# A change to a kernel

A Trainium2 kernel in Tile. Each change is traced through the code before it is run; then its result is given, and at the end why.

## The inputs

From the reference program:

~~~python
D_MODEL = 1024
BATCH = 1
SEQ = 1024
DEPTH = 1
MLA_HEADS = 8
QK_NOPE = 64
QK_ROPE = 32
V_DIM = 64
Q_LORA = 384
KV_LORA = 256
ROPE_BASE = 10000.0
Q_BLOCK = 128
MLA_OUT = MLA_HEADS * V_DIM
RWKV_HEADS = 8
RWKV_HEAD = 64
RWKV_DIM = RWKV_HEADS * RWKV_HEAD
DECAY_LORA = 64
AAA_LORA = 64
GATE_LORA = 128
LNX_EPS = 64e-5
N_DIR = 2
N_BRANCH = 2
MLA_IN = Q_LORA + KV_LORA + QK_ROPE
RWKV_IN = 3 * RWKV_DIM + N_DIR * DECAY_LORA + N_DIR * AAA_LORA + GATE_LORA
GATE_IN = N_BRANCH * D_MODEL
IN_DIM = MLA_IN + RWKV_IN + GATE_IN
N_GROUPS = 4
EXPERTS_PER_GROUP = 8
N_EXPERTS = N_GROUPS * EXPERTS_PER_GROUP
TOP_K = 2
D_EXPERT = 256
MOE_BLOCK = 128
NORM_EPS = 1e-6
DEPTH_2 = 2
N_MIXERS = 2
HEAD_DIM = 64
N_Q_HEADS = D_MODEL // HEAD_DIM
N_KV_HEADS = N_Q_HEADS // 4
GQA_GROUP = N_Q_HEADS // N_KV_HEADS
WINDOW = 128
BLOCK = 128
ROT_DIM = HEAD_DIM // 4
ROPE_THETA = 500000.0
LRU_WIDTH = D_MODEL
LRU_BLOCKS = 4
LRU_BLOCK_W = LRU_WIDTH // LRU_BLOCKS
CONV_WIDTH = 4
def setup_inputs(seed=0):
    out = dict(first_inputs(seed))
    for name, value in second_inputs(seed + 1).items():
        if name != "x":
            out[name + "_2"] = value
    return out
def setup_inputs(seed=0):
    import zlib
    import numpy as np
    out = dict(_drawn_inputs(seed))
    spreads = {}
    factors = {'q_norm_g': 8.0,
     'kv_norm_g': 8.0,
     'k_k': 62.824,
     'lnx_g': 29.592,
     'lnx_b': 29.685,
     'gate_b': 8.0,
     'router_group_b': 23.763,
     'router_expert_b': 27.484,
     'attn_sink_2': 64.0,
     'lru_b_rgate_2': 56.771,
     'lru_b_igate_2': 33.373,
     'w_up': 3.797,
     'a0': 4.512,
     'k_a': 6.872,
     'r_k': 3.189,
     'norm_ffn_g': 6.366}
    for name, (base, spread) in spreads.items():
        noise = np.random.default_rng([zlib.crc32(name.encode()), seed]).standard_normal(out[name].shape)
        drawn = base * np.exp(spread * noise) if base else spread * noise
        out[name] = __import__('jax').numpy.asarray(drawn.astype(out[name].dtype))
    for name, factor in factors.items():
        out[name] = (out[name] * factor).astype(out[name].dtype)
    return out
~~~

## The kernel

This version passes the check below. Parts that the changes do not touch are left out, as marked.

~~~python
from contextlib import ExitStack
import numpy as np
import concourse.bass as bass
import concourse.tile as tile
from concourse import mybir
F32 = mybir.dt.float32
F32R = mybir.dt.float32r
BF16 = mybir.dt.bfloat16
I32 = mybir.dt.int32
AF = mybir.ActivationFunctionType
OP = mybir.AluOpType
AX = mybir.AxisListType
T = 1024
D = 1024
KD = D // 128
NPAIR = 4
CH = 64
# ... lines 18 to 72 left out
def _vectors(i):
    cols, o = [], 0
    def add(name, a):
# ... lines 76 to 79 left out
        cols.append(a)
# ... lines 81 to 92 left out
def arrays(i):
# ... lines 94 to 101 left out
    order = list(range(1536, 1920))
    for p in range(4):
        for s in range(3):
            order += [512 * s + 128 * p + c for c in range(128)]
    idx = [RW0 + c for c in order] + list(range(640))
# ... lines 107 to 121 left out
    for h in range(8):
        n, r, w = wq[:, h, :64], wq[:, h, 64:], wq[:, h, sw]
        hq.append(np.concatenate([r, w, n] if h % 2 else [n, r, w], 1))
# ... lines 125 to 164 left out
    a["w13"] = _chunks(np.concatenate([i["w1"][0], i["w3"][0]], 2))
    a["w2"] = np.ascontiguousarray(i["w2"][0].reshape(32, 2, 128, 1024).transpose(0, 2, 1, 3)).reshape(32, 128, 2048)
    return a
class Prog:
    def __init__(self, tc, A):
        self.tc, self.nc, self.A = tc, tc.nc, A
    def consts(self, pool, temp):
        nc = self.nc
        tiles = []
        for p, n in ((temp, "cstb"), (pool, "cst")):
            t = p.tile([128, self.A[n].shape[1]], F32, name=n)
            nc.sync.dma_start(t, self.A[n])
            tiles.append(t)
# ... lines 178 to 214 left out
    def v(self, name, j=None):
        o, n = VOFF[name]
        if j is None:
            return self.vec[:, o:o + n]
        return self.vec[:, o + j:o + j + 1]
    def split(self, hi, lo, src):
        return self.nc.scalar.activation(hi, src, AF.Copy), self.nc.vector.tensor_sub(lo, src, hi.bitcast(F32))
# ... lines 222 to 233 left out
    def mm3(self, ps, lh, ll, rh, rl, first, last):
        t = self.nc.tensor
        t.matmul(ps, lh, rh, start=first, stop=False)
        t.matmul(ps, lh, rl, start=False, stop=False)
        t.matmul(ps, ll, rh, start=False, stop=last)
    def order(self, later, first):
        self.tc.add_manual_dep(later.ins, first.ins.name, mybir.DependencyInfo(
            mybir.DependencyClass.NoSync, mybir.DependencyReason.DATA), reason="one accumulation at a time")
# ... lines 242 to 264 left out
def s1(P, hpool, wpool, psum, dbg=None):
    nc, A = P.nc, P.A
# ... lines 267 to 281 left out
def z_tile(P, spool, psum, hT, m, use):
    nc = P.nc
    hh, hl = hT
    raw = spool.tile([128, KD, 128], F32, name="w_raw", bufs=1)
    nc.sync.dma_start(raw, P.A["w_in"][m].rearrange("p (k c) -> p k c", c=128))
    wh = spool.tile([128, KD, 128], F32R, name="w_hi")
    wl = spool.tile([128, KD, 128], F32R, name="w_lo")
    P.split(wh, wl, raw)
# ... lines 290 to 295 left out
def phase_a(P, zpool, spool, psum, hT, after=lambda j: None):
# ... lines 297 to 310 left out
    for m in range(37):
# ... lines 312 to 323 left out
        elif m < 20:
# ... lines 325 to 337 left out
            src = pt[:, 0:16].rearrange("p (b o) -> p b o", o=2)[:, :, 0]
            if j in (0, 3):
                nc.vector.tensor_copy(P.sms[:, w], src)
            else:
                nc.vector.tensor_add(P.sms[:, w], P.sms[:, w], src)
# ... lines 343 to 367 left out
class Rwkv:
    def __init__(self, P, pool, big, tmp, pc):
        self.P, self.pool, self.big, self.tmp, self.pc = P, pool, big, tmp, pc
# ... lines 371 to 379 left out
    def own(self, dram, pool, psw):
# ... lines 381 to 387 left out
        for b in range(4):
            t = pool.tile([128, NH, 128], F32, name=f"bd{b}", bufs=1)
            self.P.nc.gpsimd.memset(t, 0.0)
            self.bd.append(t)
    def ps(self, u=None):
        if not isinstance(u, int):
            return (self.pc if u is None else u).tile([128, 2, 512], F32, name="pc")[:, 0]
# ... lines 395 to 400 left out
    def load(self, name, src, g):
        t = self.t(name)
        self.P.nc.sync.dma_start(t, src[:, HT * g:HT * g + HT])
        return t
# ... lines 405 to 407 left out
    def stats(self, src, scale, u=None):
        P, nc, ps = self.P, self.P.nc, self.ps(u)
        for b in range(4):
            nc.tensor.matmul(ps[:, 2 * b:2 * b + 2], src[:, 128 * b:128 * b + 128], P.c("h2"), start=True, stop=True)
# ... lines 412 to 415 left out
        P, nc, ps = self.P, self.P.nc, self.ps(u)
# ... lines 417 to 422 left out
    def keys(self, p, g):
        P, nc, tmp = self.P, self.P.nc, self.tmp
        k = self.load("k", P.zr[3 * p + 1], g)
# ... lines 426 to 435 left out
        P, nc, ps = self.P, self.P.nc, self.ps(0)
# ... lines 437 to 455 left out
    def gram(self, lb, AR, da, mask, dr):
        P, nc = self.P, self.P.nc
        for g in range(2):
# ... lines 459 to 464 left out
            if mask is None:
# ... lines 466 to 469 left out
    def prep(self, p, d, g):
        P, nc, pool, tmp = self.P, self.P.nc, self.pp, self.pp
# ... lines 472 to 492 left out
        W = self.t("t0")
        nc.scalar.activation(W, cum, AF.Exp, scale=-CDEC)
# ... lines 495 to 497 left out
        k = self.load("k", P.zr[3 * p + 1], tg)
        kn = self.load("nkk", P.kn[p], tg)
# ... lines 500 to 505 left out
        r = self.load("r", P.zr[3 * p], tg)
# ... lines 507 to 521 left out
        v = self.load("v", P.zr[3 * p + 2], tg)
# ... lines 523 to 537 left out
    def inverse(self, p):
        P, nc, pool = self.P, self.P.nc, self.pp
# ... lines 540 to 546 left out
        at = lambda u, h, b: slice(32 * u + 16 * h + 8 * b, 32 * u + 16 * h + 8 * b + 8)
        for u in units:
            for h, b in part:
                nc.sync.dma_start(Ld[at(u, h, b)], L[u, rows(h, b), :, 32 * b:32 * b + 32].rearrange("j c t -> c j t"))
# ... lines 551 to 562 left out
        for u in units:
# ... lines 564 to 569 left out
            for x, t in ((0, Xn), (1, XT)):
                for h, b in part:
                    nc.sync.dma_start(t[rows(h, b), :, 32 * b:32 * b + 32], E[at(u, h, b), x].rearrange("c i j -> i c j"))
# ... lines 573 to 584 left out
    def finish(self, p, g, u=None):
        P, nc, tmp = self.P, self.P.nc, self.tmp
        y, y1 = self.load("y0", P.yd[p], g), self.load("y1", P.yd[4 + p], 1 - g)
# ... lines 588 to 600 left out
        ks, k1 = self.load("kds", P.kd[2 * p], g), self.load("kd1", P.kd[2 * p + 1], 1 - g)
        nc.vector.tensor_add(ks, ks, k1[:, ::-1])
        bo = self.load("r", P.zr[3 * p], g)
        v = self.load("v", P.zr[3 * p + 2], g)
        sg = self.load("sgd", P.sgd, g)
# ... lines 606 to 616 left out
def rwkv_chain(P, pool, psum, p):
# ... lines 618 to 621 left out
    def mm(ps, terms):
        last = [None, None]
        n = len(terms(0))
        for x in range(n):
            for u in U2:
                l, r = terms(u)[x]
                for h in range(2):
                    i = nc.tensor.matmul(ps[h2[h], h, 64 * u:64 * u + 64], l[h2[h]], r[h2[h]],
                                         start=(x == 0 and u == 0), stop=(x == n - 1), skip_group_check=True)
                    if last[h] is not None:
                        P.order(i, last[h])
# ... lines 633 to 636 left out
    for c in range(NCH):
# ... lines 638 to 642 left out
        A, Rr = (R[:, :, 128 * o + CH * m:128 * o + CH * m + CH] for m in range(2))
# ... lines 644 to 646 left out
        if S is not None:
# ... lines 648 to 652 left out
        mm(ps, lambda u: ([(A[:, u], S[:, u])] if S is not None else []) + [(LA[:, u], VT[:, u])])
# ... lines 654 to 658 left out
        if c < NCH - 1:
# ... lines 660 to 662 left out
            for h in range(2):
                src = ps[h2[h], h, 0:128].rearrange("p (u t) -> p u t", t=CH)
                if S is None:
                    nc.vector.tensor_copy(Sn[h2[h]], src)
                else:
                    nc.vector.tensor_add(Sn[h2[h]], src, SW[h2[h]])
        ps = pst()
        mm(ps, lambda u: ([(S[:, u], Rr[:, u])] if S is not None else []) + [(VT[:, u], MK[:, u]), (Ut[:, u], MB[:, u])])
# ... lines 671 to 676 left out
def mla(P, dram, pool, psum):
    nc, A = P.nc, P.A
    P.om = [dram.tile([128, T], F32, name=f"om{j}") for j in range(4)]
# ... lines 680 to 707 left out
    def keys(pr):
# ... lines 709 to 722 left out
        for g in range(2):
            ps = psum.tile([128, 4, 128], F32, name="pj", tag="pj")
            for b in range(4):
                bs = slice(128 * (4 * g + b), 128 * (4 * g + b) + 128)
                for k in range(2):
                    i = nc.tensor.matmul(ps[:, b], zk[:, k, bs], wv[:, k], start=(k == 0), stop=(k == 1))
                    if k == 0 and b:
                        P.order(i, last)
# ... lines 731 to 747 left out
    for h in range(8):
# ... lines 749 to 761 left out
            bs = slice(128 * (b % 4), 128 * (b % 4) + 128)
            S = psum.tile([128, 512], F32, name="S", bufs=MS)
            P.mm3(S, qh[:, bs], ql[:, bs], kh[:, s], kl[:, s], True, True)
            nc.vector.reduce_max(m[:, b, q:q + 1], S, axis=AX.X)
            nm = pool.tile([128, 1], F32, name="nm", bufs=4)
            nc.vector.tensor_scalar(nm, m[:, b, q:q + 1], -sc, None, op0=OP.mult)
            p = pool.tile([128, 512], F32, name="p", bufs=3)
            nc.scalar.activation(p, S, AF.Exp, bias=nm, scale=sc, accum_out=rs[:, b, q:q + 1])
            return p
        def flip(p, q):
            pp = psum.tile([128, 4, 128], F32, name="pt", bufs=MT)
            for k in range(4):
                nc.tensor.transpose(pp[:, k], p[:, 128 * k:128 * k + 128], P.c("ident"))
            pt = pool.tile([128, 4, 128], F32, name="pts", bufs=2)
            if q:
                nc.scalar.activation(pt, pp, AF.Copy)
            else:
                nc.vector.tensor_copy(pt, pp)
            return pt
        po = None
        def values(b, q, pt):
            nonlocal po, last
            if q == 0:
                po = psum.tile([128, 2, 64], F32, name="po", tag="pj")
            for k in range(4):
                i = nc.tensor.matmul(po[:, q], pt[:, k], V[:, 4 * q + k, 64 * par:64 * par + 64],
                                     start=(k == 0), stop=(k == 3))
                if q and k == 0:
                    P.order(i, last)
                last = i
            if q:
                nc.vector.tensor_copy(O2[:, b], po)
        last = None
        qq = [None]
        todo = [(b, q) for b in range(8) for q in range(2)]
        ps_, pts = {}, {}
        for n in range(len(todo) + 2):
            if n < len(todo):
                ps_[n] = score(*todo[n])
            if 0 <= n - 1 < len(todo):
                pts[n - 1] = flip(ps_.pop(n - 1), todo[n - 1][1])
            if n >= 2:
                values(*todo[n - 2], pts.pop(n - 2))
            if n == 4:
                nq = queries(h, 1)
            if n == 12 and h < 7:
                if par:
                    Vn = keys(pr + 1)
                nq = queries(h + 1, 0)
        mm = pool.tile([128, 8, 1], F32, name="mm", bufs=2)
        nc.vector.tensor_max(mm[:, :, 0], m[:, :, 0], m[:, :, 1])
        nc.vector.tensor_sub(m, m, mm.to_broadcast([128, 8, 2]))
        nc.scalar.activation(m, m, AF.Exp, scale=sc)
        nc.vector.tensor_mul(rs, rs, m)
        nc.vector.tensor_add(mm[:, :, 0], rs[:, :, 0], rs[:, :, 1])
        nc.vector.reciprocal(mm, mm)
        nc.vector.tensor_mul(m, m, mm.to_broadcast([128, 8, 2]))
        nc.vector.tensor_mul(O2, O2, m[:, :, :, None].to_broadcast([128, 8, 2, 64]))
        nc.vector.tensor_add(O[:, :, 64 * par:64 * par + 64], O2[:, :, 0], O2[:, :, 1])
        if par:
            for g in range(2):
                pp = psum.tile([128, 4, 128], F32, name="pj", tag="pj")
                for k in range(4):
                    nc.tensor.transpose(pp[:, k], O[:, 4 * g + k], P.c("ident"))
                ot = pool.tile([128, 512], F32, name="ot", bufs=1)
                nc.scalar.activation(ot, pp.rearrange("p a t -> p (a t)"), AF.Copy)
# ... lines 828 to 847 stand in the diff
        return tuple(t.rearrange("p (n c) -> p n c", n=n) for t in (hi, lo))
    def hold(self, free, n, act, dve):
        self.late = [()] * free + [(act, dve)] * n
def branch_out(P, W, pools, pb, psum, src, done):
    nc, A = P.nc, P.A
    opool, gpool, pool = pools
    for q in range(2):
        s = slice(512 * q, 512 * q + 512)
        oh = opool.tile([128, 8, 512], F32R, name="oh")
        ol = opool.tile([128, 8, 512], F32R, name="ol")
        for j in range(8):
            o = opool.tile([128, 512], F32, name="oraw", bufs=3)
            nc.sync.dma_start(o, src[j][:, s])
            P.split(oh[:, j], ol[:, j], o)
        mh = pool.tile([128, 8, 512], F32R, name="mh")
        ml = pool.tile([128, 8, 512], F32R, name="ml")
        for m2 in range(4):
            wh, wl = W(A["w_br"][m2], 16)
            for i in range(2):
                m = 2 * m2 + i
                p2 = []
                for br in range(2):
                    ps = pb.tile([128, 512], F32, name=f"br{br}", bufs=1 + br)
                    for k in range(4):
                        kk, x = 4 * br + k, 8 * i + 4 * br + k
                        P.mm3(ps, wh[:, x], wl[:, x], oh[:, kk], ol[:, kk], k == 0, k == 3)
                    p2.append(ps)
                t = []
                for br in range(2):
                    g = gpool.tile([128, 512], F32, name="gate", bufs=6)
                    nc.sync.dma_start(g, P.gt[8 * br + m][:, s])
                    nc.vector.scalar_tensor_tensor(g, g, 1.0, p2[br], op0=OP.add, op1=OP.mult)
                    t.append(g)
                nc.vector.tensor_add(t[0], t[0], t[1])
                nc.scalar.activation(mh[:, m], t[0], AF.Copy, scale=0.5)
                nc.vector.scalar_tensor_tensor(ml[:, m], t[0], 0.5, mh[:, m].bitcast(F32), op0=OP.mult,
                                               op1=OP.subtract)
        xs = []
        for n in range(2):
            w = [W(A["w_out"][2 * n + h], 4) for h in range(2)]
            for b in range(4):
                if n == 0:
                    x = pool.tile([128, D], F32, name="x1", bufs=5)
                    nc.sync.dma_start(x, A["x"][4 * q + b])
                    xs.append(x)
                bs = slice(128 * b, 128 * b + 128)
                ps = psum.tile([128, 512], F32, name="wo", bufs=2)
                for k in range(8):
                    wh, wl = w[k // 4]
                    P.mm3(ps, mh[:, k, bs], ml[:, k, bs], wh[:, k % 4], wl[:, k % 4], k == 0, k == 7)
                x = xs[b][:, 512 * n:512 * n + 512]
                nc.vector.tensor_add(x, x, ps)
                if n == 1:
                    done(4 * q + b, xs[b])
def row_scale(P, pool, x, g, bufs=2):
    nc = P.nc
    ss = pool.tile([128, 1], F32, name="n_ss", bufs=4)
    rs = pool.tile([128, 1], F32, name="n_rs", bufs=4)
    out = pool.tile([128, D], F32, name="n_out", bufs=bufs)
    nc.scalar.activation(out, x, AF.Square, accum_out=ss)
    nc.vector.tensor_scalar(ss, ss, 1.0 / D, 1e-6, op0=OP.mult, op1=OP.add)
    P.rsqrt1(pool, rs, ss)
    nc.vector.scalar_tensor_tensor(out, x, rs, g, op0=OP.mult, op1=OP.mult)
    return out
def transpose_rows(P, psum, x, dst):
    for g in range(2):
# ... lines 914 to 917 left out
class Moe1:
    def __init__(self, P, dram, keep, pool, psum):
        nc, A = P.nc, P.A
        self.P, self.pool, self.psum = P, pool, psum
# ... lines 922 to 936 left out
        P, nc = self.P, self.P.nc
# ... lines 938 to 946 left out
    def first(self, x, m, n, name):
        nc, sm = self.P.nc, self.sm
        oh = sm.tile([128, 8, n], F32, name=name)
        io = self.P.c("iota32")[:, None, 0:n].to_broadcast([128, 8, n])
        bc = lambda a: a[:, :, None].to_broadcast([128, 8, n])
        ix = sm.tile([128, 8], F32, name=name + "_ix")
        nc.vector.tensor_tensor(oh, x, bc(m), op=OP.is_lt)
        nc.vector.scalar_tensor_tensor(oh, oh, 64.0, io, op0=OP.mult, op1=OP.add)
        nc.vector.tensor_reduce(ix, oh, axis=AX.X, op=OP.min)
        nc.vector.tensor_tensor(oh, io, bc(ix), op=OP.is_equal)
        return oh
    def route(self, sm):
        P, nc, self.sm = self.P, self.P.nc, sm
# ... lines 960 to 964 left out
        goh = self.first(lgg, gm, 4, "goh")
# ... lines 966 to 976 left out
        oh0 = self.first(sel, m0, 8, "oh0")
        nc.vector.scalar_tensor_tensor(sel, oh0, -1e30, sel, op0=OP.mult, op1=OP.add)
        nc.vector.reduce_max(m1, sel, axis=AX.X)
        oh1 = self.first(sel, m1, 8, "oh1")
# ... lines 981 to 1011 left out
        nc.vector.tensor_single_scalar(ci, ci, 7, op=OP.arith_shift_right)
        xb, end = sm.tile([128, 32], F32, name="xb"), sm.tile([128, 32], F32, name="xend")
        nc.vector.tensor_scalar(xb, ci, 0.0, None, op0=OP.max)
        nc.vector.tensor_tensor_scan(end, P.c("one32"), xb, 0.0, op0=OP.mult, op1=OP.add)
        le = sm.tile([128, 16, 32], F32, name="le")
        nc.vector.tensor_tensor(le, end[:, None, :].to_broadcast([128, 16, 32]),
                                P.c("iota32")[:, 0:16, None].to_broadcast([128, 16, 32]), op=OP.is_le)
        ov = self.keep.tile([128, 2, 16], F32, name="m_ov")
        nc.vector.reduce_sum(ov[:, 0], le, axis=AX.X)
        nc.vector.tensor_mul(le, le, xb[:, None, :].to_broadcast([128, 16, 32]))
        nc.vector.reduce_sum(ov[:, 1], le, axis=AX.X)
        nc.vector.tensor_sub(ov[:, 1], P.c("iota32")[:, 0:16], ov[:, 1])
        nc.vector.tensor_scalar(ov[:, 1], ov[:, 1], 128.0, 128.0, op0=OP.mult, op1=OP.add)
        nc.vector.tensor_scalar(ov[:, 0], ov[:, 0], 31.0, None, op0=OP.min)
        self.ov = ov
        self.oi = self.keep.tile([1, 8], I32, name="m_oi")
        nc.vector.tensor_copy(self.oi, end[0:1, 31:32].to_broadcast([1, 8]))
    def fetch(self, pm, a1):
        P, nc, pool = self.P, self.P.nc, self.pool
        oh = pool.tile([128, 8, 128], BF16, name="m_oh", bufs=2)
        nc.vector.tensor_tensor(oh, P.iota1[:, None, :].to_broadcast([128, 8, 128]),
                                pm[:, :, None].to_broadcast([128, 8, 128]), op=OP.is_equal)
        ps = self.psum.tile([128, 512], F32, name="mi", bufs=1)
        for b in range(8):
            nc.tensor.matmul(ps[:, 0:6], oh[:, b], a1(b), start=(b == 0), stop=(b == 7))
        e = pool.tile([128, 1], F32, name="m_e", bufs=4)
        nc.vector.tensor_scalar(e, ps[:, 0:1], 0.5, 4096.0, op0=OP.is_lt, op1=OP.mult)
        sums = pool.tile([128, 2], F32, name="m_sums", bufs=4)
        nc.vector.reduce_sum(sums, ps[:, 0:6].rearrange("p (a c) -> p a c", c=3), axis=AX.X)
        ix = pool.tile([128, 1], I32, name="m_ix", bufs=4)
        nc.vector.scalar_tensor_tensor(ix, e, -1.0, sums[:, 0:1], op0=OP.add, op1=OP.add)
        xg = pool.tile([128, D], F32, name="m_xg", bufs=2)
        nc.gpsimd.memset(xg, 0.0)
        nc.gpsimd.indirect_dma_start(out=xg, out_offset=None, in_=self.h2,
                                     in_offset=bass.IndirectOffsetOnAxis(ap=ix[:, :1], axis=0),
                                     bounds_check=T - 1, oob_is_err=False)
        return ix, sums[:, 1:2], split_rows(P, pool, self.psum, xg)
    def expert(self, e):
        return self.fetch(self.pb[:, :, e], lambda b: self.a1[:, b, e])
    def hidden(self, xt, w):
        P, nc, pool = self.P, self.P.nc, self.pool
        xh, xl = xt
        ps = self.psum.tile([128, 512], F32, name="g1", bufs=2)
        for k in range(8):
            wh, wl = w[k // 4]
            P.mm3(ps, xh[:, k], xl[:, k], wh[:, k % 4], wl[:, k % 4], k == 0, k == 7)
        hid = pool.tile([128, 256], F32, name="m_hid", bufs=2)
        nc.scalar.activation(hid, ps[:, 0:256], AF.Silu)
        nc.vector.tensor_mul(hid, hid, ps[:, 256:512])
        return hid
    def output(self, hid, w, ix, gate):
        P, nc, pool = self.P, self.P.nc, self.pool
        pt = self.psum.tile([128, 4, 128], F32, name="th", bufs=1)
        for k in range(2):
            nc.tensor.transpose(pt[:, k], hid[:, 128 * k:128 * k + 128], P.c("ident"))
        hh, hl = (pool.tile([128, 2, 128], F32R, name=n, bufs=2) for n in ("m_hh", "m_hl"))
        P.split(hh, hl, pt[:, 0:2])
        wh, wl = w
        y = pool.tile([128, D], F32, name="m_y", bufs=2)
        for n in range(2):
            ps = self.psum.tile([128, 512], F32, name="g2", bufs=2)
            for k in range(2):
                P.mm3(ps, hh[:, k], hl[:, k], wh[:, 2 * k + n], wl[:, 2 * k + n], k == 0, k == 1)
            nc.scalar.activation(y[:, 512 * n:512 * n + 512], ps, AF.Copy, scale=gate)
        nc.gpsimd.indirect_dma_start(out=self.x1, out_offset=bass.IndirectOffsetOnAxis(ap=ix[:, :1], axis=0),
                                     in_=y, in_offset=None, bounds_check=T - 1, oob_is_err=False,
                                     compute_op=OP.add)
    def experts(self, W, dram):
        A = self.P.A
        first = lambda e: [W(A["w13"][e, j], 4) for j in range(2)]
        w, f, h = first(0), {0: self.expert(0)}, {}
        self.overflow(W, dram)
        for e in range(33):
            if e < 32:
                if e:
                    w = first(e)
                if e < 31:
                    f[e + 1] = self.expert(e + 1)
                ix, gate, xt = f.pop(e)
                h[e] = (self.hidden(xt, w), ix, gate)
            if e:
                hid, ix, gate = h.pop(e - 1)
                self.output(hid, W(A["w2"][e - 1], 4), ix, gate)
    def overflow(self, W, dram):
        P, nc, pool, A = self.P, self.P.nc, self.pool, self.P.A
        pmd, a1d = dram.tile([128, 8, 32], F32, name="m_pmd"), dram.tile([128, 8, 32, 6], BF16, name="m_a1d")
        ovd = dram.tile([128, 2, 16], F32, name="m_ovd")
        n = nc.values_load(self.oi[0:1, 0:1], min_val=0, max_val=15)
        with P.tc.For_i(0, n, 1) as j:
            nc.sync.dma_start(pmd, self.pm)
            nc.sync.dma_start(a1d, self.a1)
            nc.sync.dma_start(ovd, self.ov)
            o = pool.tile([128, 2], F32, name="o_ov", bufs=1)
            nc.sync.dma_start(o, ovd[:, 0:2, bass.ds(j, 1)].rearrange("p a o -> p (a o)"))
            oe = pool.tile([1, 8], I32, name="o_e", bufs=1)
            nc.vector.tensor_copy(oe, o[0:1, 0:1].to_broadcast([1, 8]))
            e = nc.values_load(oe[0:1, 0:1], min_val=0, max_val=31)
            pm = pool.tile([128, 8], F32, name="o_pm", bufs=1)
            nc.sync.dma_start(pm, pmd[:, :, bass.ds(e, 1)].rearrange("p b o -> p (b o)"))
            a1 = pool.tile([128, 8, 6], BF16, name="o_a1", bufs=1)
            nc.sync.dma_start(a1, a1d[:, :, bass.ds(e, 1)].rearrange("p b o c -> p b (o c)"))
            pb = pool.tile([128, 8], BF16, name="o_pb", bufs=1)
            nc.vector.tensor_scalar(pb, pm, o[:, 1:2], None, op0=OP.subtract)
            ix, gate, xt = self.fetch(pb, lambda b: a1[:, b])
            one = lambda a: a.rearrange("o p c -> (o p) c")
            w13 = A["w13"].rearrange("e j p c -> j e p c")
            w = [W(one(w13[i][bass.ds(e, 1)]), 4) for i in range(2)]
            hid = self.hidden(xt, w)
            self.output(hid, W(one(A["w2"][bass.ds(e, 1)]), 4), ix, gate)
    def combine(self, b):
        x = self.pool.tile([128, D], F32, name="m_x", bufs=6)
        self.P.nc.sync.dma_start(x, self.x1[128 * b:128 * b + 128])
        return x
def split_rows(P, pool, psum, x):
    xh, xl = (pool.tile([128, 8, 128], F32R, name=n, bufs=2) for n in ("xth", "xtl"))
    transpose_rows(P, psum, x, lambda g, ps: P.split(xh[:, 4 * g:4 * g + 4], xl[:, 4 * g:4 * g + 4], ps))
    return xh, xl
class Norm:
    def __init__(self, P, pool, keep, row):
        self.P, self.pool = P, pool
        self.g, self.b = (keep.tile([128, D], F32, name=f"ln_{n}") for n in "gb")
        for i, t in enumerate((self.g, self.b)):
            P.nc.sync.dma_start(t, P.A["rows"][row + i:row + i + 1].to_broadcast([128, D]))
    def __call__(self, x, out):
        P, nc, pool = self.P, self.P.nc, self.pool
        st = pool.tile([128, 2, 6], F32, name="ln_st", bufs=4)
        mv = pool.tile([128, 2], F32, name="ln_mv", bufs=4)
        for i in range(2):
            nc.vector.bn_stats(st[:, i], x[:, 512 * i:512 * i + 512])
        nc.vector.bn_aggr(mv, st)
        ve = pool.tile([128, 3], F32, name="ln_ve", bufs=4)
        nc.vector.tensor_scalar(ve[:, 0:1], mv[:, 1:2], 1e-5, None, op0=OP.add)
        P.rsqrt1(pool, ve[:, 1:2], ve[:, 0:1])
        nc.vector.scalar_tensor_tensor(ve[:, 2:3], mv[:, 0:1], -1.0, ve[:, 1:2], op0=OP.mult, op1=OP.mult)
        nc.scalar.activation(out, x, AF.Identity, scale=ve[:, 1:2], bias=ve[:, 2:3])
        nc.vector.tensor_mul(out, out, self.g)
        nc.vector.tensor_add(out, out, self.b)
def x_parts(pool):
    return tuple(pool.tile([128, 8, 8, 128], F32R, name=n) for n in ("xTh", "xTl"))
def attention(P, W, pool, psums, xT, xpool, qd):
    nc, A = P.nc, P.A
    pss, psum = psums
    xh, xl = xT
    tab = pool.tile([128, 8, 2, 16], F32, name="a_tab")
    nc.sync.dma_start(tab, A["rope2"])
    sink = pool.tile([128, 16], F32, name="a_sink")
    nc.sync.dma_start(sink, A["sink"].to_broadcast([128, 16]))
    nsink = pool.tile([128, 16], F32, name="a_nsink")
    nc.vector.tensor_scalar(nsink, sink, -1.0, None, op0=OP.mult)
    mask = pool.tile([128, 384], F32, name="a_mask")
    nc.sync.dma_start(mask, A["band"])
    kh, kl = (pool.tile([128, 4, T], F32R, name=n) for n in ("a_kh", "a_kl"))
# ... lines 1164 to 1203 left out
    class Unit:
# ... lines 1205 to 1238 left out
        def values(self, hd, pt):
# ... lines 1240 to 1242 left out
            for k, x in enumerate(self.kb):
                ins = nc.tensor.matmul(self.po[:, hd], pt[:, k], V[:, x, 64 * g:64 * g + 64], start=(k == 0),
                                       stop=(k == len(self.kb) - 1), skip_group_check=True)
                if self.last is not None:
                    P.order(ins, self.last)
# ... lines 1248 to 1261 left out
    for i in range(len(todo) + 5):
# ... lines 1263 to 1267 left out
        if 0 <= i - 1 < len(todo):
            b, n, hd = todo[i - 1]
            pts[i - 1] = unit[b, n].flip(hd, ps.pop(i - 1))
        if 0 <= i - 2 < len(todo):
            b, n, hd = todo[i - 2]
            unit[b, n].values(hd, pts.pop(i - 2))
        if 0 <= i - 5 < len(todo):
            b, n, hd = todo[i - 5]
            if hd == 7:
                unit.pop((b, n)).out()
    return oh, ol
def load_parts(P, xpool, pool, src):
    oh, ol = x_parts(xpool)
    for q in range(2):
        for j in range(8):
            o = pool.tile([128, 4, 128], F32, name="p_o", bufs=3)
            P.nc.sync.dma_start(o, src[j][:, 512 * q:512 * q + 512].rearrange("p (b t) -> p b t", t=128))
# ... lines 1285 to 1298 left out
    P.nc.vector.scalar_tensor_tensor(out, x, ALPHA, ps, op0=OP.mult, op1=OP.add)
class Moe2:
    def __init__(self, P, keep, pool, psum, layer, x, acc):
        nc, A = P.nc, P.A
        self.P, self.pool, self.psum, self.layer, self.x, self.acc = P, pool, psum, layer, x, acc
# ... lines 1304 to 1310 left out
        P, nc, pool = self.P, self.P.nc, self.pool
# ... lines 1312 to 1323 left out
        P, nc = self.P, self.P.nc
# ... lines 1325 to 1388 left out
        return act, nc.vector.scalar_tensor_tensor(self.pm, before(sel), 1.0, sel, op0=OP.add, op1=OP.mult)
    def fetch(self, e):
        P, nc, pool = self.P, self.P.nc, self.pool
# ... lines 1392 to 1397 left out
        ix = pool.tile([128, 1], I32, name="e_ix", bufs=4)
        sums = pool.tile([128, 2], F32, name="e_sums", bufs=4)
        nc.vector.reduce_sum(sums, ps[:, 0:6].rearrange("p (a c) -> p a c", c=3), axis=AX.X)
        nc.vector.tensor_copy(ix, sums[:, 0:1])
        xg = pool.tile([128, D], F32, name="e_xg", bufs=2)
        nc.gpsimd.indirect_dma_start(out=xg, out_offset=None, in_=self.x,
                                     in_offset=bass.IndirectOffsetOnAxis(ap=ix[:, :1], axis=0))
        return ix, sums[:, 1:2], split_rows(P, pool, self.psum, xg)
    def hidden(self, xt, wsrc, W, h):
        P, nc, pool = self.P, self.P.nc, self.pool
        xh, xl = xt
        pp = []
        for part in range(2):
# ... lines 1411 to 1416 left out
            pp.append(ps)
        hid = pool.tile([128, 512], F32, name="e_hid", bufs=2)
        nc.scalar.activation(hid, pp[0], AF.Silu)
        nc.vector.tensor_mul(hid, hid, pp[1])
        return hid
    def flip(self, hid):
        P, nc, pool = self.P, self.P.nc, self.pool
        pt = self.psum.tile([128, 4, 128], F32, name="tr", bufs=2)
        for k in range(4):
            nc.tensor.transpose(pt[:, k], hid[:, 128 * k:128 * k + 128], P.c("ident"))
# ... lines 1427 to 1429 left out
    def output(self, hT, wsrc, W, ix, gate):
        P, nc, pool = self.P, self.P.nc, self.pool
        y = pool.tile([128, D], F32, name="e_y", bufs=2)
        for n in range(2):
            ps = self.psum.tile([128, 512], F32, name="g2", bufs=2)
            for q in range(2):
                wh, wl = W(wsrc[2 * n + q], 4)
                hh, hl = hT[q]
                for k in range(4):
                    P.mm3(ps, hh[:, k], hl[:, k], wh[:, k], wl[:, k], q + k == 0, q + k == 4)
            nc.scalar.activation(y[:, 512 * n:512 * n + 512], ps, AF.Copy, scale=gate)
        nc.gpsimd.indirect_dma_start(out=self.acc, out_offset=bass.IndirectOffsetOnAxis(ap=ix[:, :1], axis=0),
                                     in_=y, in_offset=None, compute_op=OP.add)
    def experts(self, W):
        gu, dn = self.P.A["w_gu"][self.layer], self.P.A["w_dn"][self.layer]
        nxt = self.fetch(0)
        for e in range(16):
            ix, gate, xt = nxt
# ... lines 1448 to 1452 left out
            self.output(hT, dn[e], W, ix, gate)
def lru(P, W, pool, psz, psg, xT, ho):
    nc, A = P.nc, P.A
# ... lines 1456 to 1489 left out
    for n in range(4):
        w = W(A["lru_in"][2 * n], 16)
        xc, ch, cl = [], [], []
        for i in range(2):
# ... lines 1494 to 1506 left out
            xc.append(c)
            ch.append(h)
            cl.append(l)
        wg = W(A["lru_g"][n], 16)
        wi = W(A["lru_in"][2 * n + 1], 16)
        for i in range(2):
            m = 2 * n + i
            gate = []
            av, uv, qv = [], [], []
            for d in range(2):
                v = 8 * d + m
                act = []
                for g in range(2):
                    ps = psg.tile([128, 2, 512], F32, name="lg", bufs=2)
                    for k in range(2):
                        x = ((d * 2 + g) * 2 + k) * 2 + i
                        for q in range(2):
                            s = slice(512 * q, 512 * q + 512)
                            P.mm3(ps[:, q], wg[0][:, x], wg[1][:, x], ch[k][:, s], cl[k][:, s], k == 0, k == 1)
                    o = new("l_ri", 3)
                    nc.scalar.activation(o, ps.rearrange("p q t -> p (q t)"), AF.Tanh,
                                         bias=hb[:, 16 * g + v:16 * g + v + 1], scale=0.5)
                    act.append(o)
                r, ig = act
                a = new("l_a", 2)
                nc.scalar.activation(a, r, AF.Exp, scale=ns[:, v:v + 1], bias=ns[:, v:v + 1])
                nc.scalar.activation(r, r, AF.Tanh, scale=sp[:, v:v + 1], bias=sp[:, v:v + 1])
                a2 = new("l_a2", 2)
                nc.scalar.activation(a2, a, AF.Square)
                nc.vector.scalar_tensor_tensor(a2, a2, 1.0, r, op0=OP.add, op1=OP.mult)
                nc.vector.scalar_tensor_tensor(ig, ig, 1.0, xc[i], op0=OP.add, op1=OP.mult)
                av.append(a)
                qv.append(a2)
                uv.append(ig)
            for d in range(2):
                nc.scalar.activation(qv[d], qv[d], AF.Sqrt)
                e = 0 if d == 0 else T - 1
                nc.vector.memset(qv[d][:, e:e + 1], 1.0)
                nc.vector.scalar_tensor_tensor(uv[d], uv[d], 0.5, qv[d], op0=OP.mult, op1=OP.mult)
                rv = (lambda x: x) if d == 0 else (lambda x: x[:, ::-1])
                nc.vector.tensor_tensor_scan(rv(qv[d]), rv(av[d]), rv(uv[d]), 0.0, op0=OP.mult, op1=OP.add)
            nc.vector.tensor_add(qv[0], qv[0], qv[1])
            ge = new("l_ge", 2)
            nc.scalar.activation(ge, project(wi, i), AF.Gelu_apprx_tanh)
            nc.vector.tensor_mul(qv[0], qv[0], ge)
            nc.sync.dma_start(ho[m], qv[0])
def program(nc, tc, A, out):
    P = Prog(tc, A)
    PS, DR = bass.MemoryType.PSUM, bass.MemoryType.DRAM
    def pools(es):
        return lambda name, bufs=1, **k: es.enter_context(
            tc.tile_pool(name=name, bufs=bufs, reuse_waits="tile", **k))
    with ExitStack() as es:
        pool = pools(es)
        dram = es.enter_context(tc.tile_pool(name="dram", bufs=1, space=DR))
        cp = pool("const")
        orw = [dram.tile([128, T], F32, name=f"orw{j}") for j in range(4)]
        with ExitStack() as e:
            P.consts(cp, pools(e)("constb", side="right"))
            branches(P, dram, orw)
        W = Stream(P, pool("raw", 2), pool("parts", 3))
        with ExitStack() as e:
            p = pools(e)
            mk = p("m1keep")
            with ExitStack() as e2:
                p2 = pools(e2)
                s4, pb, ps = [p2(f"s4{x}") for x in "ogx"], p2("psb", space=PS), p2("ps4", space=PS)
                M = Moe1(P, dram, mk, p2("m1rows"), ps)
# ... lines 1575 to 1581 stand in the diff
                W.less()
            xs = [dram.tile([T, D], F32, name=f"xs{l}") for l in range(2)]
            ao = [dram.tile([128, T], F32, name=f"ao{j}") for j in range(8)]
            xe = ExitStack()
            xp = pools(xe)("xT", side="right")
            xT = x_parts(xp)
            with ExitStack() as e2:
                p2 = pools(e2)
                M.pool, ps = p2("m1c", side="right"), p2("psc", space=PS, side="right")
                nc.sync.dma_start(M.g, A["rows"][1:2].to_broadcast([128, D]))
                for b in range(8):
                    x = row_scale(P, M.pool, M.combine(b), M.g, 4)
                    to_columns(P, ps, x, xT, b, xs[0])
        for layer in range(2):
            src = xs[layer]
            w_o = A["lru_out" if layer else "w_o"]
            xm, acc, yd = (dram.tile([T, D], F32, name=f"{n}{layer}") for n in ("xm", "acc", "yd"))
            rows = lambda t, b: t[128 * b:128 * b + 128]
            with ExitStack() as e:
                p = pools(e)
                if layer == 0:
                    qd = dram.tile([16, 128, 2, 4, 128], F32, name="qd")
                    ap, psq = p("att"), p("psq", space=PS, side="right")
                    o = attention(P, W, ap, (p("pss", space=PS), p("psa", space=PS)), xT, xp, qd)
                    def spill(n, b, ps):
                        s = slice(512 * n, 512 * n + 512)
                        x = ap.tile([128, 512], F32, name="p_xh", bufs=2)
                        nc.sync.dma_start(x, rows(src, b)[:, s])
                        residual(P, x, x, ps)
                        nc.sync.dma_start(rows(yd, b)[:, s], x)
                    project_out(P, W, o, psq, 0, w_o, spill)
                else:
                    lru(P, W, p("lru"), p("psz", space=PS), p("psg", space=PS), xT, ao)
            with ExitStack() as e:
                p = pools(e)
                M = Moe2(P, p("m2keep"), None, None, layer, xm, acc)
                with ExitStack() as e2:
                    p2 = pools(e2)
                    M.pool, M.psum = p2("m2rows"), p2("psr", space=PS)
                    norm = Norm(P, M.pool, M.pool, 2 + 4 * layer)
                    ys = {}
                    def done(b):
                        x = M.pool.tile([128, D], F32, name="ln_o", bufs=2)
                        norm(ys.pop(b), x)
                        M.rows(b, x)
                    def direct(n, b, ps):
                        s = slice(512 * n, 512 * n + 512)
                        if n == 0:
                            ys[b] = M.pool.tile([128, D], F32, name="p_x", bufs=5)
                            nc.sync.dma_start(ys[b], rows(src, b))
                        residual(P, ys[b][:, s], ys[b][:, s], ps)
                        if n:
                            done(b)
                    if layer == 0:
                        for b in range(4):
                            ys[b] = M.pool.tile([128, D], F32, name="p_x", bufs=5)
                            nc.sync.dma_start(ys[b], rows(yd, b))
                            done(b)
                    else:
                        o = load_parts(P, xp, M.pool, ao)
                        project_out(P, W, o, M.psum, 0, w_o, direct)
                    project_out(P, W, o, M.psum, 1, w_o, direct)
# ... lines 1644 to 1650 stand in the diff
                    M.pool, M.psum = p2("m2"), p2("psm2", space=PS)
                    M.experts(W)
                    W.less()
                with ExitStack() as e2:
                    p2 = pools(e2)
                    if layer == 0:
                        xe = ExitStack()
                        xp = pools(xe)("xT", side="right")
                        xT = x_parts(xp)
                    fp, ps = p2("m2f", side="right"), p2("psf", space=PS, side="right")
                    norm = Norm(P, fp, fp, 4 + 4 * layer)
                    for b in range(8):
                        y, x = (fp.tile([128, D], F32, name=n, bufs=4) for n in ("f_y", "f_x"))
                        nc.sync.dma_start(y, acc[128 * b:128 * b + 128])
                        norm(y, x)
                        if layer == 0:
                            to_columns(P, ps, x, xT, b, xs[1])
                        else:
                            nc.sync.dma_start(out[b], x)
def to_columns(P, psum, x, xT, b, rows):
    P.nc.sync.dma_start(rows[128 * b:128 * b + 128], x)
    transpose_rows(P, psum, x, lambda g, ps: P.split(xT[0][:, b, 4 * g:4 * g + 4], xT[1][:, b, 4 * g:4 * g + 4], ps))
def branches(P, dram, orw):
    nc, tc = P.nc, P.tc
    PS = bass.MemoryType.PSUM
    def pools(e):
        return lambda name, bufs=1, **k: e.enter_context(
            tc.tile_pool(name=name, bufs=bufs, reuse_waits="tile", **k))
    with ExitStack() as e:
        right = pools(e)
        p = lambda name, bufs=1, **k: right(name, bufs, side="right", **k)
        P.keep(p("keep"), dram)
        ch, pc = p("ch"), p("pc", space=PS)
        R = Rwkv(P, p("rp"), p("big"), p("tmp", 1), pc)
        def after(m):
            if m in (5, 8, 11, 14):
                j = (m - 5) // 3
                for g in range(2):
                    R.keys(j, g)
                if j:
                    pair(j - 1)
            if m == 16:
                pair(3)
                R.inverse(3)
                finish(0, 0)
                own.close()
                R.big, pc3 = p("fin"), p("pc3", space=PS)
                rwkv_chain(P, p("ch3"), pc3, 3)
                finish(1)
                finish(2)
                finish(3, pc3)
        def pair(j):
            for g in range(2):
                for d in range(2):
                    R.prep(j, d, g)
                    if (g, d) == (0, 0) and j:
                        R.inverse(j - 1)
                        rwkv_chain(P, ch, pc, j - 1)
        def finish(j, u=None):
            for g in range(2):
                nc.sync.dma_start(orw[j][:, HT * g:HT * g + HT], R.finish(j, g, u))
        own = ExitStack()
        po = pools(own)
        R.own(dram, po("prep", side="right"), [po(f"pw{i}", n, space=PS, side="right") for i, n in enumerate(PW)])
        with ExitStack() as e2:
            p2 = pools(e2)
            zps, hp = p2("zps", 2, space=PS), p2("hp")
            with tc.tile_pool(name="s1p", bufs=1) as sp1:
                hT = s1(P, hp, sp1, zps)
            phase_a(P, p2("zp", 2), p2("sp", 2), zps, hT, after)
        with ExitStack() as e2:
            p2 = pools(e2)
            mla(P, dram, p2("ml"), p2("m1", space=PS))
def kernel(**inputs):
# ... lines 1725 to 1728 left out
    A = {k[3:]: nc.dram_tensor(k, v.shape, mybir.dt.from_np(v.dtype), kind="ExternalInput").ap()
# ... lines 1730 to 1735 left out
~~~

## The check

Each version is built for the chip and then run in the instruction-level simulator with its race detector on. The run must end, and the outputs must be finite and agree with the reference within bounds. A version can fail by a data race, a semaphore race, a deadlock, NaN or inf, wrong values, a read of memory that it has not written, or a refusal by the build. The simulator fills memory that was never written with NaN and refuses most reads of bytes that still belong to an earlier tile. Tile gives a tile its slot at its first write; tiles of one tag take their slots in the order in which the code first writes them, while other ready work may be reordered; a deadlock over slots is found when the kernel is built.

## Change 1, to the kernel above

~~~diff
--- before.py
+++ after.py
@@ -828,20 +828,18 @@
                 nc.sync.dma_start(P.om[pr][:, 512 * g:512 * g + 512], ot)
 class Stream:
     def __init__(self, P, raw, parts):
-        self.P, self.raw, self.parts, self.n, self.late = P, [raw], [parts], 0, []
-    def more(self, raw, parts):
-        self.raw.append(raw)
-        self.parts.append(parts)
+        self.P, self.pools, self.parts, self.n, self.late = P, [raw, raw], parts, 0, []
+    def more(self, raw, n):
+        self.pools += [raw] * n
+        self.n = 2
     def less(self):
-        self.raw.pop()
-        self.parts.pop()
+        self.pools = self.pools[0:2]
     def __call__(self, src, n):
-        i = self.n % len(self.raw)
+        raw = self.pools[self.n % len(self.pools)].tile([128, 2048], F32, name="wraw")
         self.n += 1
-        raw = self.raw[i].tile([128, 2048], F32, name="wraw")
         self.P.nc.sync.dma_start(raw, src)
-        hi = self.parts[i].tile([128, 2048], F32R, name="whi")
-        lo = self.parts[i].tile([128, 2048], F32R, name="wlo")
+        hi = self.parts.tile([128, 2048], F32R, name="whi")
+        lo = self.parts.tile([128, 2048], F32R, name="wlo")
         parts = self.P.split(hi, lo, raw)
         for i, first in zip(parts, self.late.pop(0) if self.late else ()):
             self.P.order(i, first)
@@ -1575,7 +1573,7 @@
                 branch_out(P, W, s4, pb, ps, P.om + orw, M.rows)
             with ExitStack() as e2:
                 p2 = pools(e2)
-                W.more(p2("raw2", 2), p2("parts2", 3))
+                W.more(p2("raw2", 10), 10)
                 M.pool, M.psum = p2("m1"), p2("psm1", space=PS)
                 M.route(p2("m1sm"))
                 M.experts(W, dram)
@@ -1644,7 +1642,7 @@
                     xe.close()
                     xe = ExitStack()
                     xw = pools(xe)
-                    W.more(xw("raw2", 2, side="right"), xw("parts2", 3, side="right"))
+                    W.more(xw("raw2", 9, side="right"), 9)
                     W.hold(2, 8, *M.select(p2("m2sm")))
                 with xe, ExitStack() as e2:
                     p2 = pools(e2)
~~~

### Trace

1. Diff, in order.
 - `Stream.__init__`: two raw/parts lists become one rotation list `[raw, raw]` and one fixed `self.parts` pool.
 - `more(raw, n)`: appends `n` references to a raw pool and sets `self.n = 2`; it no longer takes a parts pool.
 - `less`: cuts the list back to its first two entries.
 - `__call__`: "wraw" comes from the rotation; "whi" and "wlo" always come from `self.parts`.
 - Moe1 call: `p2("raw2", 10)` replaces `p2("raw2", 2)` and `p2("parts2", 3)`.
 - Moe2 call: `xw("raw2", 9, side="right")` replaces its two pools.
 - No PSUM bank, operand shape or explicit semaphore is touched.

2. Rotation of raw tiles. `W = Stream(P, pool("raw", 2), pool("parts", 3))` gives indices 0 and 1, both in `raw`, which has 2 slots. After the Moe1 `more` the list has 12 entries and `n` is 2. Calls 1 to 10 take `raw2` (10 slots), calls 11 and 12 take `raw`, and call 13 takes `raw2` again. Each turn of the list uses each slot once. A "wraw" tile is read only by the two instructions of `P.split(hi, lo, raw)`, so it becomes free once its split has run, provided the split gets its destination slots. After `less`, any value of `n` modulo 2 still lands on `raw`. The rotation itself is sound.

3. Operands. `hi` and `lo` keep shape [128, 2048] and type F32R; the split is still a ScalarE copy and a VectorE subtract from SBUF to SBUF. Nothing changes in legality.

4. Space. One [128, 2048] float tile is 8 KiB per partition. In Moe1 the old extra was 2*8 + 3*16 = 64 KiB and the new extra is 80 KiB, a growth of 16 KiB. In Moe2 it is 72 KiB against 64 KiB. The Trainium skill's SBUF page gives about 208 KiB usable on trn2. The visible parts in Moe1 are: stream 16 + 48, `raw2` 80, and roughly 42 in pool "m1" (m_oh 4, m_xg 8, xth and xtl 16, m_hid 2, m_hh and m_hl 4, m_y 8). That is about 186 KiB. The constants, `m1keep` and most of `m1sm` sit in lines left out, so the total cannot be formed and refusal for space stays open as a lesser possibility.

5. Parts slots: how many tiles must live together? Before the change each call alternated between two parts pools, giving 3 + 3 = 6 slots for "whi" and 6 for "wlo". Now there are 3 of each. The question is whether any stretch of code needs more than 3.

6. `branch_out` runs before `more`, so it used one pool of 3 in the passing code as well. Its largest set is the pair `w = [W(A["w_out"][2 * n + h], 4) for h in range(2)]`, that is 2 tiles; the next pair takes the third slot and then the first tile's slot, whose readers are already traced. It closes.

7. Steady Moe1 loop, middle trip e = 5. `w = first(5)` writes two tiles, `hidden` reads them, then `W(A["w2"][4], 4)` writes one and `output` reads it. At trip 6 the new pair takes the slots of the trip-5 pair, whose readers are all earlier in the code. The last trip, e = 32, writes only the `w2[31]` tile. Three slots are enough here, with less overlap.

8. First trip of Moe1. `experts` begins
 `w, f, h = first(0), {0: self.expert(0)}, {}`
 and then `self.overflow(W, dram)`. `first(0)` calls `W` twice; each call issues its split, so tiles w0 and w1 are written and take slots 0 and 1 of "whi" and of "wlo". Their last reader is `h[e] = (self.hidden(xt, w), ix, gate)` at e = 0, which stands after `overflow` returns.

9. Inside `overflow`, the body of `with P.tc.For_i(0, n, 1) as j:` contains
 `w = [W(one(w13[i][bass.ds(e, 1)]), 4) for i in range(2)]`
 followed by `self.hidden(xt, w)` and then one more `W` for `w2`. The body's first call takes slot 2. Its second call needs a fourth slot while slots 0 and 1 belong to w0 and w1 and slot 2 to the body's own first half.

10. Could slot 2 be released in time? Its tile is read by `P.mm3(ps, xh[:, k], xl[:, k], wh[:, k % 4], wl[:, k % 4], k == 0, k == 7)` for k = 0 to 3. Those four steps could run with the first half alone, then free slot 2 for the second half. However, tiles of one tag rotate in written order, so the next slot is the oldest, and the trace order matters too: the second half is written by a `W` call placed before `hidden`. If the allocator takes any slot that becomes free, the first half's reads may be scheduled ahead of the second half's split, so this escape has to be weighed: k = 0..3 read only `w[0]`, and k = 4..7 only `w[1]`. These reads are otherwise ready after `fetch`.

11. Correction to step 10: strict rotation is not established by the printed lines; Tile takes a slot from a free pool. Under the free-pool reading the single spare slot could serve the half-tiles one after another, since the split of the second half only depends on that release. Under the reading in which the second half waits for the oldest tile, it waits for w0, whose reader `hidden` at e = 0 lies beyond the loop's end. The loop cannot finish without the body's second half, and the reader cannot start until the loop has ended: a cycle.

12. Could w0 and w1 be written after the loop instead? Tiles of one tag are first written in code order, so `first(0)` precedes the body's tiles. Could `hidden` for e = 0 move before the loop? Its instructions are traced after the `For_i` block, whose back edge is by default an all-engine barrier, so it cannot. The value of `n` at run time does not help, because the body is built whatever `n` is.

13. The same place before the change: calls 1 and 2 put w0 and w1 in different pools, the body's three calls then put two tiles in one pool and one in the other, so at most 1 + 2 = 3 tiles sat in either pool. It fitted exactly, which shows that the second parts pool was carrying this overlap.

14. Moe2, briefly. `output` takes one `W` tile at a time and reads it before the next. The weight calls of `hidden` and the middle of `experts` are left out. `W.hold(2, 8, ...)` only orders splits after `select`, with two free. No loop holds tiles across it in the printed lines. Nothing further is added.

15. Weighing. The deciding place is `overflow`: two tiles held across the loop, three more requested inside, three slots in all. The likely outcome is that the build finds a slot wait that only an instruction beyond the loop can release. Serial use of the one spare slot and a space refusal are the lesser alternatives. The forecast is a deadlock found at build.

Verdict before the run: it deadlocks (chance of passing: 17 in 100).

### Result

The version deadlocked.

~~~text
DeadlockException: Deadlock detected!
Tile wraw_15637 (needed by I-15638, InstDMACopy from kernel.py::840) is waiting for a slot of tag 'wraw' (without tag= or offset=, a tile's tag is its name) of pool 'raw' (bufs=2); all of that tag's slots are held by wraw_15193, wraw_15226.
Tile whi_14867 (needed by I-14788, BassTileLoopBlock from kernel.py::1098) is waiting for a slot of tag 'whi' (without tag= or offset=, a tile's tag is its name) of pool 'parts' (bufs=3); only 2 of that tag's slots are held (by whi_14723, whi_14729), but this control-flow block can't start until as many are free as its body uses.
If the tiles on a line above must be live at the same time, raise bufs= for their tag or give some of them another tag.
  line 1730, in kernel: with tile.TileContext(nc, schedule_with_timeline_sim=True) as tc:
~~~

## Trying a fix

Steps 9 and 11 found it: `whi_14723` and `whi_14729` are likely the pair of `first(0)`, and the `BassTileLoopBlock` is the loop in `overflow`. `wraw_15637` likely only queues behind it. Calling `overflow` first frees all three slots without more space.

~~~diff
--- before.py
+++ after.py
@@ -1078,6 +1078,6 @@
         A = self.P.A
         first = lambda e: [W(A["w13"][e, j], 4) for j in range(2)]
+        self.overflow(W, dram)
         w, f, h = first(0), {0: self.expert(0)}, {}
-        self.overflow(W, dram)
         for e in range(33):
             if e < 32:
~~~

The loop body makes three `W` calls, and at its start no "whi" or "wlo" tile waits for a reader beyond the loop, so three slots suffice. Its raw tiles come from `raw2`, which has ten. Pool sizes stay as they are. The remaining risks are a second deadlock in the left-out lines of Moe2, and waits first met inside a loop that may run zero times. A pass is likely. Chance of passing: 82 in 100.

The patched version passed the check.

The pass shows that the loop can start when nothing of `W` is held across it, and that all pool sizes fit; it was not run on a chip. Whether one held tile would still fit was not tried. The patch cures the fault for the check and keeps the rotation with ten `raw2` slots. It gives up issuing `first(0)` and `self.expert(0)` ahead of the loop. That the held tiles are the pair of `first(0)` is borne out by the pass, since no other `W` call changed its place against the loop; the origin of the "wraw" wait stays likely.

## Why change 1 failed

The rule comes from the message, with a tile taking its slot at its first write: a control-flow block starts only when as many slots of a tag are free as its body uses for tiles first written in it. Tiles whose reader stands after the loop therefore add to the body's need. Before the change, alternating between two parts pools protected these lines: each pool held one tile across the loop, and the body asked for two more in one pool and one more in the other, so neither needed more than its three slots.

On a chip. The build stops while the instructions are being ordered, so no program exists and nothing reaches a chip.

The trace in hindsight. Steps 8, 9 and 13 decided it with the right counts: two tiles held, three calls in the body, and a second parts pool that had carried the overlap.

Step 9: "The body's first call takes slot 2" is false. The message has the whole `BassTileLoopBlock` waiting, with only 2 slots held, so the body takes none.

Step 10's escape, left open in step 11 as one spare slot serving "the half-tiles one after another", falls for the same reason: the slots must be free before the block starts.

Step 12 is right that `hidden` for e = 0 cannot move ahead of the loop, but the barrier at the back edge is not the reason, since it does not bar an instruction from standing before the loop. `hidden` writes tiles of the tags "g1" and "m_hid", which the body writes too, and tiles of one tag are first written in code order.

The space doubt of step 4 and the calls left open in step 14 are settled by the patched version, which passed with 10 slots in the Moe1 `raw2` and with the Moe2 pools as change 1 set them.

To carry over. When a change merges pools or cuts slots of a tag, count for each control-flow block, such as a `For_i`, the tiles of that tag held across it plus the slots its body uses. Where the body does not use the held tiles, as here, the sum must not exceed the tag's slots in that pool, because the block starts only when its body's slots are free.
